# A change to a kernel

A Trainium2 kernel in raw Bass. Each change is traced through the code before it is run; then its result is given, and at the end why.

## The inputs

From the reference program:

~~~python
D_MODEL = 1024
BATCH = 1
SEQ = 512
DEPTH = 2
MLA_HEADS = 8
MLA_NOPE = 64
MLA_ROPE = 32
MLA_V = 64
Q_LORA = 256
KV_LORA = 256
DIFF_HEADS = 4
DIFF_D = 64
D_FF = 4 * D_MODEL
MLA_WIDTH = MLA_HEADS * MLA_V
DIFF_WIDTH = DIFF_HEADS * 2 * DIFF_D
D_MIX = MLA_WIDTH + DIFF_WIDTH
OFF_CQ = 0
OFF_CKV = OFF_CQ + Q_LORA
OFF_KR = OFF_CKV + KV_LORA
OFF_DQ = OFF_KR + MLA_ROPE
OFF_DK = OFF_DQ + DIFF_HEADS * 2 * DIFF_D
OFF_DV = OFF_DK + DIFF_HEADS * 2 * DIFF_D
P_IN = OFF_DV + DIFF_HEADS * 2 * DIFF_D
Q_BLOCK = 128
ROPE_THETA = 10000.0
EPS = 1e-6
SUBLN_EPS = 1e-5
kernel_name = "hybrid_mla_diffattn_alibi_encoder"
_drawn_inputs = setup_inputs
def setup_inputs(seed: int = 0) -> dict:
    key = jax.random.key(seed)
    ks = jax.random.split(key, 18)
    f32 = jnp.float32
    L = DEPTH
    def w(k, shape, fan_in):
        return jax.random.normal(k, shape, f32) * (fan_in ** -0.5)
    def gain(k, shape):
        return 1.0 + 0.01 * jax.random.normal(k, shape, f32)
    return {
        "x": jax.random.normal(ks[0], (BATCH, SEQ, D_MODEL), f32),
        "w_in": w(ks[1], (L, D_MODEL, P_IN), D_MODEL),
        "g_mix": gain(ks[2], (L, D_MODEL)),
        "g_q": gain(ks[3], (L, Q_LORA)),
        "g_kv": gain(ks[4], (L, KV_LORA)),
        "w_uq": w(ks[5], (L, Q_LORA, MLA_HEADS * (MLA_NOPE + MLA_ROPE)), Q_LORA),
        "w_ukv": w(ks[6], (L, KV_LORA, MLA_HEADS * (MLA_NOPE + MLA_V)), KV_LORA),
        "lam_q1": 0.1 * jax.random.normal(ks[7], (L, DIFF_D), f32),
        "lam_k1": 0.1 * jax.random.normal(ks[8], (L, DIFF_D), f32),
        "lam_q2": 0.1 * jax.random.normal(ks[9], (L, DIFF_D), f32),
        "lam_k2": 0.1 * jax.random.normal(ks[10], (L, DIFF_D), f32),
        "g_sub": gain(ks[11], (L, 2 * DIFF_D)),
        "w_out": w(ks[12], (L, D_MIX, D_MODEL), D_MIX),
        "g_mlp": gain(ks[13], (L, D_MODEL)),
        "w_up": w(ks[14], (L, D_MODEL, D_FF), D_MODEL),
        "w_down": w(ks[15], (L, D_FF, D_MODEL), D_FF),
        "g_final": gain(ks[16], (D_MODEL,)),
    }
def setup_inputs(seed=0):
    import zlib
    import numpy as np
    out = dict(_drawn_inputs(seed))
    spreads = {}
    factors = {'g_mix': 5.301,
     'g_q': 8.0,
     'g_kv': 8.0,
     'lam_q2': 4.606,
     'g_sub': 26.975,
     'g_mlp': 5.051,
     'g_final': 32.244}
    for name, (base, spread) in spreads.items():
        noise = np.random.default_rng([zlib.crc32(name.encode()), seed]).standard_normal(out[name].shape)
        drawn = base * np.exp(spread * noise) if base else spread * noise
        out[name] = __import__('jax').numpy.asarray(drawn.astype(out[name].dtype))
    for name, factor in factors.items():
        out[name] = (out[name] * factor).astype(out[name].dtype)
    return out
~~~

## The kernel

This version passes the check below. Parts that the changes do not touch are left out, as marked.

~~~python
import math
from contextlib import ExitStack
import concourse.bass as bass
from concourse import mybir
F32 = mybir.dt.float32
F32R = mybir.dt.float32r
ALU = mybir.AluOpType
ACT = mybir.ActivationFunctionType
AX_X = mybir.AxisListType.X
P = 128
SEQ, D_MODEL, DEPTH = 512, 1024, 2
KD = D_MODEL // P
TT = SEQ // P
MLA_HEADS, NOPE, ROPE, MLA_V = 8, 64, 32, 64
LORA = 256
KC = LORA // P
DIFF_HEADS, DIFF_D = 4, 64
D_FF = 4 * D_MODEL
QK = NOPE + ROPE
DIFF_W = DIFF_HEADS * 2 * DIFF_D
OFF_CQ, OFF_CKV, OFF_KR = 0, LORA, 2 * LORA
OFF_DQ = OFF_KR + ROPE
OFF_DK = OFF_DQ + DIFF_W
OFF_DV = OFF_DK + DIFF_W
P_IN = OFF_DV + DIFF_W
EPS, SUBLN_EPS = 1e-6, 1e-5
ROPE_THETA = 10000.0
FC = 4
CHUNKS = D_FF // (FC * P)
BLK = 1024
NEGD = SEQ + (TT - 1) * P
C_TABQ, C_TABK, C_NEGD = 0, SEQ, 2 * SEQ
C_SIGN = C_NEGD + NEGD
C_INIT = C_SIGN + DEPTH
C_GSC = C_INIT + DEPTH
C_W = C_GSC + DEPTH
G_MIX, G_MLP = 0, DEPTH * KD
G_FINAL = 2 * DEPTH * KD
G_Q = G_FINAL + KD
G_KV = G_Q + DEPTH * KC
G_SUB = G_KV + DEPTH * KC
G_ROWS = G_SUB + DEPTH
SLOPES = [2.0 ** (-8.0 * (h + 1) / DIFF_HEADS) for h in range(DIFF_HEADS)]
DSTEPS = DIFF_HEADS * TT
MSTEPS = MLA_HEADS * TT
STEPS = DSTEPS + MSTEPS
LATENT_USES = ["cq0", "cq1", "ckv0", "ckv1", "kr"]
HEAD_USES = [f"{d}{g}" for g in range(DIFF_HEADS) for d in ("dk", "dq")]
FIRST_USES = HEAD_USES[:3]
def fillers():
    fill = {n: [] for n in range(STEPS)}
    fill[0].append(("dq1", range(0, KD)))
    for g in range(2, DIFF_HEADS):
        n = TT * (g - 2) + 1
        for use in (f"dk{g}", f"dq{g}"):
            fill[n].append((use, range(0, KD // 2)))
            fill[n + 1].append((use, range(KD // 2, KD)))
            n += 2
    for tt in range(TT):
        fill[DSTEPS - 7 + tt].append((f"v{tt}", range(KC)))
    fill[DSTEPS - 3] += [("kp0", range(KC)), ("q0", range(KC))]
    fill[DSTEPS - 2] += [("q1", range(KC))]
    for hd in range(MLA_HEADS - 2):
        n = DSTEPS + 1 + TT * hd
        if hd % 2 == 0:
            fill[n + 2].append((f"kp{hd // 2 + 1}", range(KC)))
        fill[n].append((f"q{hd + 2}", range(KC)))
    for j, (a, b) in enumerate(OUTD_STEPS):
        fill[a].append((f"outd{j}", range(0, 2)))
        fill[b].append((f"outd{j}", range(2, TT)))
    return fill
OUTD_STEPS = [(23, 24), (27, 28), (31, 32), (35, 36), (39, 40), (41, 42), (43, 44), (45, 46)]
FILL = fillers()
def ended(n):
    if n not in FILL:
        return []
    return [u for u, part in FILL[n] if part[-1] == {"o": TT, "d": KD}.get(u[0], KC) - 1]
FILL_USES = [u for n in range(STEPS) for u in ended(n)]
LAST_Q = f"q{MLA_HEADS - 1}"
HALVES = list(range(KD // 2, KD)) + list(range(KD // 2))
OUTM_USES = [f"outm{j}" for j in HALVES]
def mlp_order():
    order = [("up", 0)]
    for c in range(CHUNKS):
        if c + 1 < CHUNKS:
            order.append(("up", c + 1))
        order.append(("down", c))
    return order
MLP_USES = [f"{kind}{c}_{i}" for kind, c in mlp_order() for i in range(FC if kind == "up" else KD)]
EARLY_USES = LATENT_USES + FIRST_USES + FILL_USES
USES = EARLY_USES + OUTM_USES + MLP_USES
USE = {u: k for k, u in enumerate(USES)}
BANK = {}
for names, banks in ((EARLY_USES, (0, 1)), (OUTM_USES + MLP_USES, (0, 1, 2, 3))):
    for k, u in enumerate(names):
        BANK[u] = banks[k % len(banks)]
NTH = {}
BANK_USES = [0] * 4
# ... lines 99 to 101 left out
MISC = ["mix_c", "mix_b", "q_c", "q_b", "kv_c", "kv_b"]
# ... lines 103 to 105 left out
MISC_AT = {m: k for k, m in enumerate(MISC)}
BLOCKS = [(u, 0) for u in LATENT_USES] + [("dv", b) for b in range(TT)] + [(u, 0) for u in HEAD_USES]
# ... lines 108 to 111 left out
BLOCK_AT = {b: k for k, b in enumerate(BLOCKS)}
NBLK = len(BLOCKS)
STAGES = 2
RING = 4
SLOTS = RING + 1
OUTD_AT, OUTM_AT = BLOCK_AT[("outd", 0)], BLOCK_AT[("outm", 2)]
SLOT = [b % RING if b < OUTD_AT else
# ... lines 119 to 121 left out
STAGE = [b % STAGES for b in range(NBLK)]
assert (NBLK - OUTM_AT) % RING == 0
assert SLOT[BLOCK_AT[("ukv", 0)]] == RING - 1
def previous(b, slots=SLOT):
    before = [a for a in range(b) if slots[a] == slots[b]]
    if before:
        return before[-1]
    return max(a for a in range(NBLK) if slots[a] == slots[b]) - NBLK
CHAIN = 3 + DSTEPS
def trunk(nc, x, w_in, g_mix, g_q, g_kv, w_uq, w_ukv, lam_q1, lam_k1, lam_q2, lam_k2,
          g_sub, w_out, g_mlp, w_up, w_down, g_final, cst, out):
    at_byte = [16512]
    def place(name, shape, dt, at=None):
        size = 4 * int(math.prod(shape[1:]))
        if at is None:
            at = at_byte[0]
            at_byte[0] += -(-size // 32) * 32
        return nc.alloc_sbuf_tensor_at(name, shape, dt, offset=at)
# ... lines 140 to 151 left out
    q_hi = place("q_hi", [P, 2, SEQ], F32R, region + 16 * kb)
    q_lo = place("q_lo", [P, 2, SEQ], F32R, region + 20 * kb)
# ... lines 154 to 173 left out
    tmp_y = place("tmp_y", [P, 2, SEQ], F32)
# ... lines 175 to 193 left out
    tabq = consts[:, C_TABQ:C_TABQ + SEQ]
    tabk = consts[:, C_TABK:C_TABK + SEQ]
    sign = consts[0:4, C_SIGN:C_SIGN + DEPTH]
    with ExitStack() as ctx:
        bank = [ctx.enter_context(nc.psum_tensor(f"bank{b}", [P, SEQ], F32)) for b in range(8)]
        MISC_BANK, SC_BANKS, TR_BANKS, DV_BANKS = bank[5], bank[2:5], bank[6:8], [bank[2], bank[3], bank[6], bank[7]]
        per_layer, counters = {}, []
        def counter(name, per):
            sem = ctx.enter_context(nc.semaphore(name))
            per_layer[id(sem)] = per
            counters.append(sem)
            return sem
        def once(name):
            return ctx.enter_context(nc.semaphore(name))
# ... lines 208 to 211 left out
        misc_done, misc_free = counter("misc_done", len(MISC)), counter("misc_free", len(MISC))
        u_hi_made, u_lo_made = counter("u_hi_made", 2 * KD), counter("u_lo_made", 2 * KD)
        sq_ready, ss_acc = counter("sq_ready", 2 * KD + 2 * KC), counter("ss_acc", 2 * KD + 2 * KC)
# ... lines 215 to 218 left out
        d_hi_made, d_lo_made = counter("d_hi_made", 2 * DIFF_HEADS), counter("d_lo_made", 2 * DIFF_HEADS)
        dv_done, dv_hi_made, dv_lo_made = (counter(n, TT) for n in ("dv_done", "dv_hi_made", "dv_lo_made"))
        v_hi_made, k_hi_made = counter("v_hi_made", TT), counter("k_hi_made", MLA_HEADS)
        qf_ready, q_hi_made, q_lo_made = (counter(n, MLA_HEADS) for n in ("qf_ready", "q_hi_made", "q_lo_made"))
# ... lines 223 to 227 left out
        o_half = counter("o_half", MLA_HEADS)
        o_hi_made, o_lo_made = counter("o_hi_made", KD), counter("o_lo_made", KD)
# ... lines 230 to 235 left out
        def val(sem, l, k):
            return (l + 1) * per_layer[id(sem)] + k
        def freed(use):
            return bank_free[BANK[use]]
        def read_out(l, use):
            return freed(use), val(freed(use), l, NTH[use] + 1)
        def taken(l, use):
            return freed(use), val(freed(use), l, NTH[use])
        def stream_ready(l, j):
            return read_out(l - 1, f"down{CHUNKS - 1}_{j}")
# ... lines 246 to 261 left out
        def staged(l, b):
            s = STAGE[b]
            return stage_full[s], (l * STAGE.count(s) + STAGE[:b].count(s) + 1) * 16
        def o_tile(n):
            if n < DIFF_HEADS:
                return dq_hi[:, n, :], dq_lo[:, n, :]
            return u_hi[:, n - DIFF_HEADS, :], u_low(n - DIFF_HEADS)
        def e_slot(t):
            return e_t[:, t, :] if t < 4 else e_x[:, t - 4, :]
        def u_low(k):
            return u_lo[:, (k + KD // 2) % KD, :]
        def layers(eng):
            return range(DEPTH)
        def cols(tile, base, l, per=1):
            return tile[:, bass.ds(l * per + base, 1)]
# ... lines 277 to 348 left out
            def power(l, m, k, dst):
                pool.wait_ge(misc_free, val(misc_free, l, m + 1))
                nc.gpsimd.tensor_tensor(dst[:, :], rc[:, :], mhalf[:, :], ALU.pow).then_inc(pow_done, 1)
# ... lines 352 to 360 left out
        def _(act):
# ... lines 362 to 371 left out
            def split(l, b):
                s, r = SLOT[b], STAGE[b]
                act.wait_ge(*staged(l, b))
                act.wait_ge(*block_used(l, previous(b)))
                hi, st, parts = block_parts(b)
                for d, f, n in parts:
                    last = nc.scalar.activation(hi(w_hi, s)[:, :, d:d + n], st(r)[:, :, f:f + n], ACT.Copy)
                last.then_inc(w_hi_made, 1)
            def square(l, n, src):
                act.wait_ge(ss_acc, val(ss_acc, l, n - 1))
                nc.scalar.activation(tmp_s[:, n % 2, :], src, ACT.Square).then_inc(sq_ready, 1)
            def exp_diff(l, e, i):
                act.wait_ge(sc_free, val(sc_free, l, e + 1))
                t = e % 6
                nc.scalar.activation(e_slot(t), e_slot(t), ACT.Exp, scale=-1.0, bias=nmx[:, t:t + 1],
                                     accum_out=rsum[:, t:t + 1]).then_inc(e_ready, 1)
            def t1(l, i):
                act.wait_ge(coef_ready, val(coef_ready, l, i + 1))
                t = 2 * (i % 3) + 1
                nc.scalar.activation(e_slot(t), e_slot(t), ACT.Copy, scale=coefs[:, t:t + 1]).then_inc(t1_ready, 1)
            def normalise(l, i):
                act.wait_ge(coef_ready, val(coef_ready, l, DSTEPS + i + 1))
                nc.scalar.activation(e_t[:, i % 4, :], e_t[:, i % 4, :], ACT.Copy, scale=coefs[:, i % 4:i % 4 + 1]
                                     ).then_inc(p_ready, 1)
            def exp_mla(l, i):
                act.wait_ge(mx_ready, val(mx_ready, l, i + 1))
                act.wait_ge(tr_done, val(tr_done, l, DSTEPS + i - 3))
                if i < 4:
                    act.wait_ge(tr_done, val(tr_done, l, DSTEPS))
                e = 2 * DSTEPS + i
                nc.scalar.activation(e_t[:, i % 4, :], SC_BANKS[e % 3][:, :], ACT.Exp, bias=nmx[:, i % 4:i % 4 + 1],
                                     accum_out=rsum[:, i % 4:i % 4 + 1]).then_inc(sc_free, 1)
            def hi_pt(l, n):
                act.wait_ge(tr_done, val(tr_done, l, n + 1))
                if n % TT == 0:
                    g = n // TT
                    act.wait_ge(misc_done, val(misc_done, l, MISC_AT[f"pv{g - 1}"] + 1 if g else 0))
                q = n % TT
                nc.scalar.activation(pt_hi[:, :, q * P:(q + 1) * P], TR_BANKS[n % 2].rearrange("p (k c) -> p k c", k=TT),
                                     ACT.Copy).then_inc(pt_hi_made, 1)
            def gen(l, use):
                if use[0] == "d":
                    i = HEAD_USES.index(use)
                    act.wait_ge(*read_out(l, use))
                    nc.scalar.activation((dq_hi if i % 2 else dk_hi)[:, i // 2, :], tmp_y[:, i % 2, :], ACT.Copy
                                         ).then_inc(d_hi_made, 1)
                    split(l, BLOCK_AT[(use, 0)] + RING)
                elif use[0] == "v":
                    tt = int(use[1:])
                    act.wait_ge(proj_done, val(proj_done, l, USE[use] + 1))
                    nc.scalar.activation(v_pack[:, tt, :, 0, :], bank[BANK[use]].rearrange("p (h c) -> p h c", h=MLA_HEADS),
                                         ACT.Copy).then_inc(v_hi_made, 1)
                elif use[0] == "k":
                    j = int(use[2:])
                    act.wait_ge(proj_done, val(proj_done, l, USE[use] + 1))
                    act.wait_ge(sc_done, val(sc_done, l, 2 * DSTEPS + max(0, TT * (2 * j - 2))))
                    if j == 1:
                        act.wait_ge(misc_done, val(misc_done, l, MISC_AT[f"pv{DIFF_HEADS - 1}"] + 1))
                    for p in range(2):
                        nc.scalar.activation(k_pack[0:NOPE, 2 * (j % 2) + p, 0, :],
                                             bank[BANK[use]][p * NOPE:(p + 1) * NOPE, :], ACT.Copy
                                             ).then_inc(k_hi_made, 1)
                elif use[0] == "q":
                    hd = int(use[1:])
                    act.wait_ge(qf_ready, val(qf_ready, l, hd + 1))
                    act.wait_ge(sc_done, val(sc_done, l, 2 * DSTEPS + max(0, TT * (hd - 1))))
                    nc.scalar.activation(q_hi[0:QK, hd % 2, :], tmp_y[0:QK, 0, :], ACT.Copy).then_inc(q_hi_made, 1)
            def pv_out(l, g):
                act.wait_ge(misc_done, val(misc_done, l, MISC_AT[f"pv{g}"] + 1))
                if g < DIFF_HEADS:
                    act.wait_ge(o_lo_made, val(o_lo_made, l, g))
                    nc.scalar.activation(tmp_s[:, 0, :], MISC_BANK[:, :], ACT.Copy)
                    nc.scalar.activation(tmp_s[:, 1, :], MISC_BANK[:, :], ACT.Square).then_inc(misc_free, 1)
                else:
                    act.wait_ge(misc_free, val(misc_free, l, MISC_AT[f"pv{g}"]))
                    nc.scalar.activation(tmp_s[0:MLA_V, 1, :], MISC_BANK[MLA_V:P, :], ACT.Copy).then_inc(o_half, 1)
            def o_split(l, n, t):
                if n < DIFF_HEADS:
                    act.wait_ge(misc_free, val(misc_free, l, MISC_AT[f"sub{n}_b"] + 1))
                else:
                    act.wait_ge(misc_free, val(misc_free, l, MISC_AT[f"pv{2 * n - DIFF_HEADS + 1}"] + 1))
                nc.scalar.activation(t[0], tmp_s[:, 0, :], ACT.Copy).then_inc(o_hi_made, 1)
# ... lines 454 to 456 left out
            for l in layers(act):
# ... lines 458 to 464 left out
                for k, use in enumerate(LATENT_USES):
# ... lines 466 to 470 left out
                    else:
                        act.wait_ge(*read_out(l, use))
                        square(l, KD + k, e_t[:, k, :])
                for b in range(TT):
# ... lines 475 to 519 left out
                for k, j in enumerate(HALVES):
                    if k % 2:
                        split(l, OUTM_AT + k // 2 + RING)
                    act.wait_ge(*read_out(l, f"outm{j}"))
                    square(l, KD + 2 * KC + k, h[:, j, :])
                    if k < KD // 2:
# ... lines 526 to 533 left out
                for kind, c in mlp_order():
                    for i in range(FC):
# ... lines 536 to 540 left out
                        if kind == "up":
                            act.wait_ge(hid_f, val(hid_f, l, f + 1))
                            if i == 0:
                                if c >= 2:
                                    act.wait_ge(proj_done, val(proj_done, l, USE[f"down{c - 2}_{KD - 1}"] + 1))
                            nc.scalar.activation(hid_hi[:, c % 2, i, :], tmp_y[:, 1, :], ACT.Copy).then_inc(hid_hi_made, 1)
                            f += 1
            for j in range(KD):
# ... lines 549 to 551 left out
        def _(dve):
            chain = [0]
            def link(l, ins):
                chain[0] += 1
                ins.then_inc(chain_done, 1)
                dve.wait_ge(chain_done, val(chain_done, l, chain[0]))
            def split(l, b):
                s, r = SLOT[b], STAGE[b]
                dve.wait_ge(w_hi_made, val(w_hi_made, l, b + 1))
                if BLOCKS[b][0] == "kr":
                    dve.wait_ge(*block_used(l, previous(b)))
                hi, st, parts = block_parts(b)
                for d, f, n in parts:
                    dst = (hi(w_hi, s)[:, :, 2 * ROPE + d:2 * ROPE + d + n] if BLOCKS[b][0] == "kr"
                           else hi(w_lo, s)[:, :, d:d + n])
                    last = nc.vector.tensor_tensor(dst, st(r)[:, :, f:f + n],
                                                   hi(w_hi, s)[:, :, d:d + n].bitcast(F32), ALU.subtract)
                last.then_inc(w_lo_made, 1)
            def add_square(l, n, first):
                dve.wait_ge(sq_ready, val(sq_ready, l, n + 1))
                if first:
                    nc.vector.tensor_copy(ss[:, :], tmp_s[:, n % 2, :]).then_inc(ss_acc, 1)
                else:
                    dve.wait_ge(ss_acc, val(ss_acc, l, n))
                    nc.vector.tensor_tensor(ss[:, :], ss[:, :], tmp_s[:, n % 2, :], ALU.add).then_inc(ss_acc, 1)
            def stat_col(l, m, count, eps):
                dve.wait_ge(misc_done, val(misc_done, l, m + 1))
                nc.vector.tensor_scalar(rc[:, :], MISC_BANK[:, 0:TT], 1.0 / count, eps, ALU.mult, ALU.add
                                        ).then_inc(misc_free, 1)
            def stat_diag(l, k, src):
                dve.wait_ge(pow_done, val(pow_done, l, k + 1))
                for tt in range(TT):
                    last = nc.vector.tensor_scalar(diag[:, tt, :], ident[:, :], src[:, tt:tt + 1], None, ALU.mult)
                last.then_inc(diag_ready, 1)
            def stat_row(l, m, dst):
                dve.wait_ge(misc_done, val(misc_done, l, m + 1))
                nc.vector.tensor_copy(dst, MISC_BANK[:, :]).then_inc(misc_free, 1)
                dve.wait_ge(misc_free, val(misc_free, l, m + 1))
            def ttr(l, e):
                i, m = divmod(e, 2)
                hd, qt = divmod(i, TT)
                dve.wait_ge(sc_done, val(sc_done, l, e + 1))
                dve.wait_ge(tr_done, val(tr_done, l, i - 2 if i >= 3 else 0))
                off = C_NEGD + (TT - 1 - qt) * P
                nc.vector.tensor_tensor_reduce(e_slot(e % 6), SC_BANKS[e % 3][:, :], consts[:, off:off + SEQ],
                                               -SLOPES[hd], 3.0e38, ALU.add, ALU.min, nmx[:, e % 6:e % 6 + 1]
                                               ).then_inc(sc_free, 1)
            def coef(l, i):
                t = 2 * (i % 3)
                dve.wait_ge(e_ready, val(e_ready, l, 2 * i + 2))
                link(l, nc.vector.reciprocal(coefs[:, t:t + 2], rsum[:, t:t + 2]))
                nc.vector.tensor_scalar(coefs[:, t + 1:t + 2], coefs[:, t + 1:t + 2], cols(lam_b, 0, l), None, ALU.mult
                                        ).then_inc(coef_ready, 1)
            def weights(l, i):
                t = 2 * (i % 3)
                dve.wait_ge(t1_ready, val(t1_ready, l, i + 1))
                nc.vector.scalar_tensor_tensor(out=e_slot(t), in0=e_slot(t), scalar=coefs[:, t:t + 1],
                                               in1=e_slot(t + 1), op0=ALU.mult, op1=ALU.subtract
                                               ).then_inc(w_ready, 1)
            def row_max(l, i):
                e = 2 * DSTEPS + i
                dve.wait_ge(sc_done, val(sc_done, l, e + 1))
                nc.vector.tensor_reduce(nmx[:, i % 4:i % 4 + 1], SC_BANKS[e % 3][:, :], AX_X, ALU.max, negate=True
                                        ).then_inc(mx_ready, 1)
            def inverse_sum(l, i):
                dve.wait_ge(sc_free, val(sc_free, l, 2 * DSTEPS + i + 1))
                nc.vector.reciprocal(coefs[:, i % 4:i % 4 + 1], rsum[:, i % 4:i % 4 + 1]).then_inc(coef_ready, 1)
            def lo_pt(l, n):
                q = n % TT
                dve.wait_ge(pt_hi_made, val(pt_hi_made, l, n + 1))
                piece = lambda t: t[:, :, q * P:(q + 1) * P]
                nc.vector.tensor_tensor(piece(pt_lo), TR_BANKS[n % 2].rearrange("p (k c) -> p k c", k=TT),
                                        piece(pt_hi).bitcast(F32), ALU.subtract).then_inc(pt_lo_made, 1)
            def gen(l, use):
                b = bank[BANK[use]]
                dve.wait_ge(proj_done, val(proj_done, l, USE[use] + 1))
                if use[0] == "d":
                    i = HEAD_USES.index(use)
                    if i % 2 == 0:
                        nc.vector.tensor_tensor(tmp_y[:, 0, :], b[:, :], rb[:, :], ALU.mult).then_inc(freed(use), 1)
                    else:
                        c = DIFF_D ** -0.5 / SLOPES[i // 2]
                        nc.vector.scalar_tensor_tensor(out=tmp_y[:, 1, :], in0=b[:, :], scalar=c, in1=rb[:, :],
                                                       op0=ALU.mult, op1=ALU.mult).then_inc(freed(use), 1)
                    dst, hi = (dq_lo, dq_hi) if i % 2 else (dk_lo, dk_hi)
                    dve.wait_ge(d_hi_made, val(d_hi_made, l, i + 1))
                    nc.vector.tensor_tensor(dst[:, i // 2, :], tmp_y[:, i % 2, :], hi[:, i // 2, :].bitcast(F32),
                                            ALU.subtract).then_inc(d_lo_made, 1)
                    split(l, BLOCK_AT[(use, 0)] + RING)
                elif use[0] == "o":
                    j = int(use[4:])
                    dve.wait_ge(sq_ready, val(sq_ready, l, j + 1))
                    nc.vector.tensor_tensor(h[:, j, :], h[:, j, :], b[:, :], ALU.add).then_inc(freed(use), 1)
                elif use[0] == "v":
                    tt = int(use[1:])
                    dve.wait_ge(v_hi_made, val(v_hi_made, l, tt + 1))
                    nc.vector.tensor_tensor(v_pack[:, tt, :, 1, :], b.rearrange("p (h c) -> p h c", h=MLA_HEADS),
                                            v_pack[:, tt, :, 0, :].bitcast(F32), ALU.subtract).then_inc(freed(use), 1)
                elif use[0] == "k":
                    j = int(use[2:])
                    for p in range(2):
                        dve.wait_ge(k_hi_made, val(k_hi_made, l, 2 * j + p + 1))
                        s = 2 * (j % 2) + p
                        last = nc.vector.tensor_tensor(k_pack[0:NOPE, s, 1, :], b[p * NOPE:(p + 1) * NOPE, :],
                                                       k_pack[0:NOPE, s, 0, :].bitcast(F32), ALU.subtract)
                    last.then_inc(freed(use), 1)
                else:
                    hd = int(use[1:])
                    nc.vector.tensor_tensor(tmp_y[0:QK, 0, :], b[0:QK, :], tabq[0:QK, :], ALU.mult)
                    nc.vector.tensor_tensor(tmp_y[NOPE:QK, 1, :], b[QK:P, :], tabq[QK:P, :], ALU.mult
                                            ).then_inc(freed(use), 1)
                    dve.wait_ge(*read_out(l, use))
                    nc.vector.tensor_tensor(tmp_y[NOPE:QK, 0, :], tmp_y[NOPE:QK, 0, :], tmp_y[NOPE:QK, 1, :], ALU.add
                                            ).then_inc(qf_ready, 1)
            def gen_q_low(l, hd):
                dve.wait_ge(q_hi_made, val(q_hi_made, l, hd + 1))
                nc.vector.tensor_tensor(q_lo[0:QK, hd % 2, :], tmp_y[0:QK, 0, :], q_hi[0:QK, hd % 2, :].bitcast(F32),
                                        ALU.subtract).then_inc(q_lo_made, 1)
            def o_low(l, n, t):
                dve.wait_ge(o_hi_made, val(o_hi_made, l, n + 1))
                nc.vector.tensor_tensor(t[1], tmp_s[:, 0, :], t[0].bitcast(F32), ALU.subtract
                                        ).then_inc(o_lo_made, 1)
            def pv_out(l, g):
                hd = g - DIFF_HEADS
                p = (hd % 2) * MLA_V
                dve.wait_ge(o_half, val(o_half, l, hd + 1))
                nc.vector.tensor_tensor(tmp_s[p:p + MLA_V, 0, :], MISC_BANK[0:MLA_V, :], tmp_s[0:MLA_V, 1, :], ALU.add
                                        ).then_inc(misc_free, 1)
            def stream_low(l, k, j):
                dve.wait_ge(u_hi_made, val(u_hi_made, l, KD + k + 1))
                nc.vector.scalar_tensor_tensor(out=u_low(j), in0=h[:, j, :], scalar=cols(g_cols, G_MLP + j, l, KD),
                                               in1=u_hi[:, j, :].bitcast(F32), op0=ALU.mult, op1=ALU.subtract
                                               ).then_inc(u_lo_made, 1)
            for j in range(KD):
                dve.wait_ge(xt_done, j + 1)
                nc.vector.tensor_copy(h[:, j, :], bank[j % 4][:, :]).then_inc(bank_free[j % 4], 1)
                if j == 0:
                    dve.wait_ge(gt_done, 1)
                    nc.vector.tensor_copy(g_cols[:, :], bank[6][:, 0:G_ROWS]).then_inc(gt_copied, 1)
            dve.wait_ge(g_in, 160)
            nc.vector.tensor_tensor_reduce(lam_r[:, 0, :], lam_r[:, 0, :], lam_r[:, 1, :], 1.0, 0.0, ALU.mult, ALU.add,
# ... lines 693 to 696 left out
            dve.wait_ge(lam_e, 2)
            nc.vector.tensor_scalar(lam_s[:, 2:2 + DEPTH], sign, lam_s[:, 1:2], None, ALU.mult).then_inc(lam_m, 1)
            dve.wait_ge(lam_m, 2)
            nc.vector.tensor_tensor(lam_b[:, :], bank[7][:, 0:DEPTH], consts[:, C_INIT:C_INIT + DEPTH], ALU.add
# ... lines 701 to 704 left out
            for l in layers(dve):
# ... lines 706 to 715 left out
                for k, use in enumerate(LATENT_USES):
                    b = bank[BANK[use]]
                    dve.wait_ge(proj_done, val(proj_done, l, USE[use] + 1))
                    if use != "kr":
                        nc.vector.tensor_tensor(e_t[:, k, :], b[:, :], rb[:, :], ALU.mult).then_inc(freed(use), 1)
                        if use == "cq1":
                            add_square(l, KD, True)
                            add_square(l, KD + 1, False)
                    else:
                        link(l, nc.vector.tensor_tensor(ck[0:2 * ROPE, :], tabk[0:2 * ROPE, :], rb[0:2 * ROPE, :], ALU.mult))
                        dve.wait_ge(kr_half, val(kr_half, l, 1))
                        nc.vector.tensor_tensor(krf[0:2 * ROPE, :], b[0:2 * ROPE, :], krf[0:2 * ROPE, :], ALU.add
                                                ).then_inc(freed(use), 1)
                        dve.wait_ge(*read_out(l, use))
                        link(l, nc.vector.tensor_tensor(krf[0:2 * ROPE, :], krf[0:2 * ROPE, :], ck[0:2 * ROPE, :], ALU.mult))
                        link(l, nc.vector.tensor_copy(ck[0:ROPE, :], krf[ROPE:2 * ROPE, :]))
# ... lines 732 to 739 left out
                for b in range(TT):
                    if b == 0:
                        stat_row(l, MISC_AT["q_b"], rb_c[:, :])
                        for t in range(KC):
                            nc.vector.scalar_tensor_tensor(out=e_t[:, t, :], in0=e_t[:, t, :],
                                                           scalar=cols(g_cols, G_Q + t, l, KC), in1=rb_c[:, :],
                                                           op0=ALU.mult, op1=ALU.mult).then_inc(c_ready, 1)
                    if b == 1:
                        stat_col(l, MISC_AT["kv_c"], LORA, EPS)
                        stat_diag(l, 2, rs)
                    if b == 2:
                        stat_row(l, MISC_AT["kv_b"], rb_c[:, :])
                        for t in range(KC, 2 * KC):
                            nc.vector.scalar_tensor_tensor(out=e_t[:, t, :], in0=e_t[:, t, :],
                                                           scalar=cols(g_cols, G_KV + t - KC, l, KC), in1=rb_c[:, :],
                                                           op0=ALU.mult, op1=ALU.mult).then_inc(c_ready, 1)
                    split(l, BLOCK_AT[("dv", b)] + RING)
                    if b in (1, 2):
                        for t in (0, 1) if b == 1 else (2, 3):
                            dve.wait_ge(c_hi_made, val(c_hi_made, l, t + 1))
                            nc.vector.tensor_tensor(c_lo[:, t, :], e_t[:, t, :], c_hi[:, t, :].bitcast(F32), ALU.subtract
                                                    ).then_inc(c_lo_made, 1)
                for tt in range(TT):
                    dve.wait_ge(dv_hi_made, val(dv_hi_made, l, tt + 1))
                    nc.vector.scalar_tensor_tensor(out=dv_lo[:, tt, :], in0=DV_BANKS[tt][:, :], scalar=rs_mix[:, tt:tt + 1],
                                                   in1=dv_hi[:, tt, :].bitcast(F32), op0=ALU.mult, op1=ALU.subtract
                                                   ).then_inc(dv_lo_made, 1)
                for use in FIRST_USES:
                    gen(l, use)
                for n in range(STEPS + 5):
                    if 0 < n <= DSTEPS:
                        coef(l, n - 1)
                    if n < DSTEPS:
                        ttr(l, 2 * n)
                        ttr(l, 2 * n + 1)
                    elif n == DSTEPS:
                        weights(l, n - 1)
                        row_max(l, 0)
                    elif n <= STEPS:
# ... lines 779 to 781 left out
                    g, r = divmod(n - 8, TT)
                    if r == 0 and 0 <= g < DIFF_HEADS:
                        stat_col(l, MISC_AT[f"sub{g}_c"], 2 * DIFF_D, SUBLN_EPS)
                    if r == 0 and DIFF_HEADS <= g < DIFF_HEADS + MLA_HEADS - 1:
                        pv_out(l, g)
                    if 0 < n < DSTEPS:
                        weights(l, n - 1)
                    if 3 <= n < STEPS + 3:
                        lo_pt(l, n - 3)
                    if n in (DSTEPS - 2, DSTEPS + 3):
                        for p in (0, 1) if n == DSTEPS - 2 else (2, 3):
                            dve.wait_ge(krb_hi_made, val(krb_hi_made, l, p + 1))
                            nc.vector.tensor_tensor(k_pack[NOPE:QK, p, 1, :], krf[NOPE:QK, :],
                                                    k_pack[NOPE:QK, p, 0, :].bitcast(F32), ALU.subtract
                                                    ).then_inc(krb_lo_made, 1)
                    for use in ended(n - 1):
                        gen(l, use)
                        if use[0] == "q":
                            gen_q_low(l, int(use[1:]))
                    if r == 0 and 0 <= g < DIFF_HEADS:
                        stat_diag(l, 3 + g, rs)
                    if r == 2 and 0 <= g < DIFF_HEADS:
                        dve.wait_ge(misc_done, val(misc_done, l, MISC_AT[f"sub{g}_b"] + 1))
                        nc.vector.scalar_tensor_tensor(out=tmp_s[:, 0, :], in0=tmp_s[:, 0, :], scalar=cols(gsl, 0, l),
                                                       in1=MISC_BANK[:, :], op0=ALU.mult, op1=ALU.mult
                                                       ).then_inc(misc_free, 1)
                        o_low(l, g, o_tile(g))
                    if r == 1 and g >= DIFF_HEADS and (g - DIFF_HEADS) % 2 == 1 and g < DIFF_HEADS + MLA_HEADS - 1:
                        hd = g - DIFF_HEADS
                        o_low(l, DIFF_HEADS + hd // 2, o_tile(DIFF_HEADS + hd // 2))
                    if n in OUT_SPLITS:
                        split(l, OUT_SPLITS[n])
                pv_out(l, DIFF_HEADS + MLA_HEADS - 1)
                o_low(l, KD - 1, o_tile(KD - 1))
                for k, j in enumerate(HALVES):
                    use = f"outm{j}"
                    dve.wait_ge(proj_done, val(proj_done, l, USE[use] + 1))
                    nc.vector.tensor_tensor(h[:, j, :], h[:, j, :], bank[BANK[use]][:, :], ALU.add).then_inc(freed(use), 1)
                    if k % 2:
                        split(l, OUTM_AT + k // 2 + RING)
                    add_square(l, KD + 2 * KC + k, k == 0)
                    if k < KD // 2:
                        dve.wait_ge(*read_out(l, use))
                        stream_low(l, k, j)
                for k, j in list(enumerate(HALVES))[KD // 2:]:
# ... lines 827 to 832 left out
                for kind, c in mlp_order():
                    for i in range(FC):
                        if kind == "up":
                            use = f"up{c}_{i}"
                            dve.wait_ge(proj_done, val(proj_done, l, USE[use] + 1))
                            nc.vector.tensor_tensor(tmp_y[:, 0, :], bank[BANK[use]][:, :], rb[:, :], ALU.mult
                                                    ).then_inc(freed(use), 1)
                            dve.wait_ge(*read_out(l, use))
                            nc.vector.scalar_tensor_tensor(out=tmp_y[:, 1, :], in0=tmp_y[:, 0, :], scalar=0.0,
                                                           in1=tmp_y[:, 0, :], op0=ALU.max, op1=ALU.mult
                                                           ).then_inc(hid_f, 1)
                            f += 1
                        else:
                            for j in (2 * i, 2 * i + 1):
                                use = f"down{c}_{j}"
                                dve.wait_ge(proj_done, val(proj_done, l, USE[use] + 1))
                                nc.vector.tensor_tensor(h[:, j, :], h[:, j, :], bank[BANK[use]][:, :], ALU.add
                                                        ).then_inc(freed(use), 1)
                        if b + RING < NBLK:
                            split(l, b + RING)
# ... lines 853 to 855 left out
                        if kind == "up":
                            dve.wait_ge(hid_hi_made, val(hid_hi_made, l, f))
                            nc.vector.tensor_tensor(hid_lo[:, c % 2, i, :], tmp_y[:, 1, :], hid_hi[:, c % 2, i, :].bitcast(F32),
                                                    ALU.subtract).then_inc(hid_lo_made, 1)
                assert chain[0] == CHAIN, chain[0]
            for j in range(KD):
# ... lines 862 to 865 left out
            for j in range(KD):
                if j >= 2:
                    dve.wait_ge(yt_done, j - 1)
                nc.vector.scalar_tensor_tensor(out=tmp_y[:, j % 2, :], in0=h[:, j, :],
                                               scalar=g_cols[:, G_FINAL + j:G_FINAL + j + 1],
                                               in1=rb[:, :], op0=ALU.mult, op1=ALU.mult).then_inc(y_ready, 1)
                if j:
                    dve.wait_ge(yt_done, j)
# ... lines 874 to 879 left out
        def _(pe):
            def three(acc, terms, first, last):
                for t, ((a_hi, a_lo), (b_hi, b_lo)) in enumerate(terms):
                    for m, (a, b) in enumerate(((a_hi, b_hi), (a_hi, b_lo), (a_lo, b_hi))):
                        mm = nc.tensor.matmul(acc, a, b, start=first and t == 0 and m == 0,
                                              stop=last and t == len(terms) - 1 and m == 2)
                return mm
            def wtile(s, k, w=P):
                return w_hi[:, s, k * w:(k + 1) * w], w_lo[:, s, k * w:(k + 1) * w]
            def u(k):
                return u_hi[:, k, :], u_low(k)
            def stat_c(l, m, src=None):
                pe.wait_ge(misc_free, val(misc_free, l, m))
                for tt in range(TT):
                    mm = nc.tensor.matmul(MISC_BANK[:, tt:tt + 1], (ss[:, tt * P:(tt + 1) * P] if src is None
                                                                   else src[:, tt * P:(tt + 1) * P]),
                                          ones[:, 0:1], start=True, stop=True)
                mm.then_inc(misc_done, 1)
            def stat_b(l, m, k):
                pe.wait_ge(diag_ready, val(diag_ready, l, k + 1))
                pe.wait_ge(misc_free, val(misc_free, l, m))
                nc.tensor.matmul(MISC_BANK[:, :], ones[:, :], diag.rearrange("p t c -> p (t c)"), start=True, stop=True
                                 ).then_inc(misc_done, 1)
            def scores(l, n):
                if n < DSTEPS:
                    hd, qt = divmod(n, TT)
                    if qt == 0:
                        pe.wait_ge(d_lo_made, val(d_lo_made, l, 2 * hd + 2))
                    for m in range(2):
                        e = 2 * n + m
# ... lines 910 to 914 left out
                else:
                    hd, qt = divmod(n - DSTEPS, TT)
                    e = 2 * DSTEPS + n - DSTEPS
                    if qt == 0:
                        pe.wait_ge(q_lo_made, val(q_lo_made, l, hd + 1))
                        pe.wait_ge(krb_lo_made, val(krb_lo_made, l, 2 if hd < 2 else 4))
                        pe.wait_ge(*read_out(l, f"kp{hd // 2}"))
                    pe.wait_ge(sc_free, val(sc_free, l, e - 2))
                    b = hd % 2
                    three(SC_BANKS[e % 3][:, :],
                          [((q_hi[0:QK, b, qt * P:(qt + 1) * P], q_lo[0:QK, b, qt * P:(qt + 1) * P]),
                            (k_pack[0:QK, hd % 4, 0, :], k_pack[0:QK, hd % 4, 1, :]))], True, True).then_inc(sc_done, 1)
            def turn(l, n):
                t = 2 * (n % 3) if n < DSTEPS else (n - DSTEPS) % 4
                if n < DSTEPS:
                    pe.wait_ge(w_ready, val(w_ready, l, n + 1))
                else:
                    pe.wait_ge(p_ready, val(p_ready, l, n - DSTEPS + 1))
                pe.wait_ge(pt_lo_made, val(pt_lo_made, l, n - 1))
                for kt in range(TT):
                    mm = nc.tensor.transpose(TR_BANKS[n % 2][:, kt * P:(kt + 1) * P], e_slot(t)[:, kt * P:(kt + 1) * P],
                                             ident[:, :])
                mm.then_inc(tr_done, 1)
            def values(l, g):
# ... lines 939 to 947 left out
                if hd == 0:
                    for tt in range(TT):
                        pe.wait_ge(*read_out(l, f"v{tt}"))
                for kt in range(TT):
                    for pt in (pt_hi, pt_lo):
# ... lines 953 to 955 left out
            def block_ready(l, b):
                return (w_hi_made, val(w_hi_made, l, b + 1)), (w_lo_made, val(w_lo_made, l, b + 1))
            def head_sum(l, use, part):
                high, low = block_ready(l, BLOCK_AT[(use, 0)])
                pe.wait_ge(*high)
                pe.wait_ge(*low)
                pe.wait_ge(*taken(l, use))
                for t in part:
                    mm = three(bank[BANK[use]][:, :], [(wtile(SLOT[BLOCK_AT[(use, 0)]], t), u(t))], t == 0, t == KD - 1)
                if part[-1] == KD - 1:
                    mm.then_inc(proj_done, 1)
            def out_sum(l, use, part):
# ... lines 968 to 973 left out
                for t in part:
                    n = t if name == "outd" else DIFF_HEADS + t
                    pe.wait_ge(o_lo_made, val(o_lo_made, l, n + 1))
                    w = tuple(x[:, s, t * 256 + (j % 2) * P:t * 256 + (j % 2 + 1) * P] for x in (w_hi, w_lo))
                    mm = three(bank[BANK[use]][:, :], [(w, o_tile(n))], t == 0, t == TT - 1)
# ... lines 979 to 1002 left out
            pe.wait_ge(g_in, 160)
            nc.tensor.transpose(bank[6][:, 0:G_ROWS], g_rows[0:G_ROWS, :], ident[0:G_ROWS, 0:G_ROWS]).then_inc(gt_done, 1)
            for j in range(KD):
                pe.wait_ge(x_in, 32)
# ... lines 1007 to 1146 left out
OUT_SPLITS = dict(zip((19, 30, 37, 39, 41, 43, 45, 48), range(OUTD_AT, OUTM_AT + TT)))
_INS = ["x", "w_in", "g_mix", "g_q", "g_kv", "w_uq", "w_ukv", "lam_q1", "lam_k1", "lam_q2", "lam_k2",
# ... lines 1149 to 1169 left out
def kernel(**inputs):
# ... lines 1171 to 1175 left out
    for name in _INS:
        a = np.ascontiguousarray(inputs[name])
        arrays[f"in_{name}"] = a
        args.append(nc.dram_tensor(f"in_{name}", a.shape, mybir.dt.from_np(a.dtype), kind="ExternalInput").ap())
    c = shape_constants(np)
    arrays["in_cst"] = c
    args.append(nc.dram_tensor("in_cst", c.shape, F32, kind="ExternalInput").ap())
    args.append(nc.dram_tensor("out_0", (1, SEQ, D_MODEL), F32, kind="ExternalOutput").ap())
# ... lines 1184 to 1187 left out
~~~

## The check

Each version is built for the chip and then run in the instruction-level simulator with its race detector on. The run must end, and the outputs must be finite and agree with the reference within bounds. A version can fail by a data race, a semaphore race, a deadlock, NaN or inf, wrong values, a read of memory that it has not written, or a refusal by the build. The simulator fills memory that was never written with NaN and refuses most reads of bytes that still belong to an earlier tile.

## Change 1, to the kernel above

~~~diff
--- before.py
+++ after.py
@@ -46,18 +46,17 @@
 STEPS = DSTEPS + MSTEPS
 LATENT_USES = ["cq0", "cq1", "ckv0", "ckv1", "kr"]
 HEAD_USES = [f"{d}{g}" for g in range(DIFF_HEADS) for d in ("dk", "dq")]
-FIRST_USES = HEAD_USES[:3]
+FIRST_USES = HEAD_USES[:4]
 def fillers():
     fill = {n: [] for n in range(STEPS)}
-    fill[0].append(("dq1", range(0, KD)))
     for g in range(2, DIFF_HEADS):
-        n = TT * (g - 2) + 1
+        n = TT * (g - 2)
         for use in (f"dk{g}", f"dq{g}"):
             fill[n].append((use, range(0, KD // 2)))
             fill[n + 1].append((use, range(KD // 2, KD)))
             n += 2
     for tt in range(TT):
-        fill[DSTEPS - 7 + tt].append((f"v{tt}", range(KC)))
+        fill[DSTEPS - 8 + tt].append((f"v{tt}", range(KC)))
     fill[DSTEPS - 3] += [("kp0", range(KC)), ("q0", range(KC))]
     fill[DSTEPS - 2] += [("q1", range(KC))]
     for hd in range(MLA_HEADS - 2):
@@ -627,21 +626,35 @@
                 dve.wait_ge(proj_done, val(proj_done, l, USE[use] + 1))
                 if use[0] == "d":
                     i = HEAD_USES.index(use)
+                    dve.wait_ge(d_lo_made, val(d_lo_made, l, max(0, i - 1)))
                     if i % 2 == 0:
                         nc.vector.tensor_tensor(tmp_y[:, 0, :], b[:, :], rb[:, :], ALU.mult).then_inc(freed(use), 1)
                     else:
                         c = DIFF_D ** -0.5 / SLOPES[i // 2]
                         nc.vector.scalar_tensor_tensor(out=tmp_y[:, 1, :], in0=b[:, :], scalar=c, in1=rb[:, :],
                                                        op0=ALU.mult, op1=ALU.mult).then_inc(freed(use), 1)
+                elif use[0] == "o":
+                    j = int(use[4:])
+                    dve.wait_ge(sq_ready, val(sq_ready, l, j + 1))
+                    nc.vector.tensor_tensor(h[:, j, :], h[:, j, :], b[:, :], ALU.add).then_inc(freed(use), 1)
+                elif use[0] == "q":
+                    dve.wait_ge(d_lo_made, val(d_lo_made, l, 2 * DIFF_HEADS))
+                    dve.wait_ge(q_lo_made, val(q_lo_made, l, int(use[1:])))
+                    nc.vector.tensor_tensor(tmp_y[0:QK, 0, :], b[0:QK, :], tabq[0:QK, :], ALU.mult)
+                    nc.vector.tensor_tensor(tmp_y[NOPE:QK, 1, :], b[QK:P, :], tabq[QK:P, :], ALU.mult
+                                            ).then_inc(freed(use), 1)
+                    dve.wait_ge(*read_out(l, use))
+                    nc.vector.tensor_tensor(tmp_y[NOPE:QK, 0, :], tmp_y[NOPE:QK, 0, :], tmp_y[NOPE:QK, 1, :], ALU.add
+                                            ).then_inc(qf_ready, 1)
+            def gen_low(l, use):
+                b = bank[BANK[use]]
+                if use[0] == "d":
+                    i = HEAD_USES.index(use)
                     dst, hi = (dq_lo, dq_hi) if i % 2 else (dk_lo, dk_hi)
                     dve.wait_ge(d_hi_made, val(d_hi_made, l, i + 1))
                     nc.vector.tensor_tensor(dst[:, i // 2, :], tmp_y[:, i % 2, :], hi[:, i // 2, :].bitcast(F32),
                                             ALU.subtract).then_inc(d_lo_made, 1)
                     split(l, BLOCK_AT[(use, 0)] + RING)
-                elif use[0] == "o":
-                    j = int(use[4:])
-                    dve.wait_ge(sq_ready, val(sq_ready, l, j + 1))
-                    nc.vector.tensor_tensor(h[:, j, :], h[:, j, :], b[:, :], ALU.add).then_inc(freed(use), 1)
                 elif use[0] == "v":
                     tt = int(use[1:])
                     dve.wait_ge(v_hi_made, val(v_hi_made, l, tt + 1))
@@ -655,18 +668,11 @@
                         last = nc.vector.tensor_tensor(k_pack[0:NOPE, s, 1, :], b[p * NOPE:(p + 1) * NOPE, :],
                                                        k_pack[0:NOPE, s, 0, :].bitcast(F32), ALU.subtract)
                     last.then_inc(freed(use), 1)
-                else:
+                elif use[0] == "q":
                     hd = int(use[1:])
-                    nc.vector.tensor_tensor(tmp_y[0:QK, 0, :], b[0:QK, :], tabq[0:QK, :], ALU.mult)
-                    nc.vector.tensor_tensor(tmp_y[NOPE:QK, 1, :], b[QK:P, :], tabq[QK:P, :], ALU.mult
-                                            ).then_inc(freed(use), 1)
-                    dve.wait_ge(*read_out(l, use))
-                    nc.vector.tensor_tensor(tmp_y[NOPE:QK, 0, :], tmp_y[NOPE:QK, 0, :], tmp_y[NOPE:QK, 1, :], ALU.add
-                                            ).then_inc(qf_ready, 1)
-            def gen_q_low(l, hd):
-                dve.wait_ge(q_hi_made, val(q_hi_made, l, hd + 1))
-                nc.vector.tensor_tensor(q_lo[0:QK, hd % 2, :], tmp_y[0:QK, 0, :], q_hi[0:QK, hd % 2, :].bitcast(F32),
-                                        ALU.subtract).then_inc(q_lo_made, 1)
+                    dve.wait_ge(q_hi_made, val(q_hi_made, l, hd + 1))
+                    nc.vector.tensor_tensor(q_lo[0:QK, hd % 2, :], tmp_y[0:QK, 0, :], q_hi[0:QK, hd % 2, :].bitcast(F32),
+                                            ALU.subtract).then_inc(q_lo_made, 1)
             def o_low(l, n, t):
                 dve.wait_ge(o_hi_made, val(o_hi_made, l, n + 1))
                 nc.vector.tensor_tensor(t[1], tmp_s[:, 0, :], t[0].bitcast(F32), ALU.subtract
@@ -766,6 +772,7 @@
                                                    ).then_inc(dv_lo_made, 1)
                 for use in FIRST_USES:
                     gen(l, use)
+                    gen_low(l, use)
                 for n in range(STEPS + 5):
                     if 0 < n <= DSTEPS:
                         coef(l, n - 1)
@@ -788,16 +795,16 @@
                         weights(l, n - 1)
                     if 3 <= n < STEPS + 3:
                         lo_pt(l, n - 3)
-                    if n in (DSTEPS - 2, DSTEPS + 3):
-                        for p in (0, 1) if n == DSTEPS - 2 else (2, 3):
+                    for use in ended(n - 2):
+                        gen_low(l, use)
+                    if n in (DSTEPS - 1, DSTEPS + 4):
+                        for p in (0, 1) if n == DSTEPS - 1 else (2, 3):
                             dve.wait_ge(krb_hi_made, val(krb_hi_made, l, p + 1))
                             nc.vector.tensor_tensor(k_pack[NOPE:QK, p, 1, :], krf[NOPE:QK, :],
                                                     k_pack[NOPE:QK, p, 0, :].bitcast(F32), ALU.subtract
                                                     ).then_inc(krb_lo_made, 1)
                     for use in ended(n - 1):
                         gen(l, use)
-                        if use[0] == "q":
-                            gen_q_low(l, int(use[1:]))
                     if r == 0 and 0 <= g < DIFF_HEADS:
                         stat_diag(l, 3 + g, rs)
                     if r == 2 and 0 <= g < DIFF_HEADS:
@@ -805,12 +812,13 @@
                         nc.vector.scalar_tensor_tensor(out=tmp_s[:, 0, :], in0=tmp_s[:, 0, :], scalar=cols(gsl, 0, l),
                                                        in1=MISC_BANK[:, :], op0=ALU.mult, op1=ALU.mult
                                                        ).then_inc(misc_free, 1)
+                    if r == 3 and 0 <= g < DIFF_HEADS:
                         o_low(l, g, o_tile(g))
                     if r == 1 and g >= DIFF_HEADS and (g - DIFF_HEADS) % 2 == 1 and g < DIFF_HEADS + MLA_HEADS - 1:
                         hd = g - DIFF_HEADS
                         o_low(l, DIFF_HEADS + hd // 2, o_tile(DIFF_HEADS + hd // 2))
-                    if n in OUT_SPLITS:
-                        split(l, OUT_SPLITS[n])
+                    if n - 1 in OUT_SPLITS:
+                        split(l, OUT_SPLITS[n - 1])
                 pv_out(l, DIFF_HEADS + MLA_HEADS - 1)
                 o_low(l, KD - 1, o_tile(KD - 1))
                 for k, j in enumerate(HALVES):
~~~

### Trace

**Step 1. Hunks in order.**
- `FIRST_USES` grows from three head uses to four. `dq1` leaves `fill[0]`, the `dk2`..`dq3` fills move one step earlier, and so do `v0`..`v3`. PSUM banks 0 and 1 and the `w_hi`/`w_lo` slots are involved.
- DVE `gen` keeps the part that reads the projection. It gains waits on `d_lo_made` and `q_lo_made`, and the low halves move to a new `gen_low`.
- The old `else` branch and `gen_q_low` become the q branches of `gen` and `gen_low`. They use `tmp_y`, `q_lo`, `qf_ready`, `q_lo_made`.
- The FIRST_USES loop calls both functions.
- In the step loop `gen_low` runs for `ended(n - 2)`, and the `krb_lo` work moves from n=14 and 19 to 15 and 20.
- `o_low` for the differential heads moves from r==2 to r==3, and the DVE out splits move one step later.

**Step 2. Fill table by hand (DSTEPS=16, STEPS=48).**
dk2 takes steps 0,1; dq2 2,3; dk3 4,5; dq3 6,7. v0..v3 take 8..11. kp0 and q0 stay at 13 and q1 at 14. Then q2 17, kp1 19, q3 21, outd0 23-24, q4 25, kp2 27, outd1 27-28, q5 29, outd2 31-32, q6 33, kp3 35, outd3 35-36, q7 37.
The order in EARLY_USES is unchanged, since dq1 was the first filler. So `BANK` and `NTH` do not change: dk0 1, dq0 0, dk1 1, dq1 0, dk2 1, ..., dq3 0, v0 1, v1 0, v2 1, v3 0, kp0 1, q0 0, q1 1.

**Step 3. Is any use dropped or handled twice?**
`ended(-1)` and `ended(-2)` return []. The loop reaches n=52, while the last fill ends at 46, so each filled use gets one `gen` and one `gen_low`. The o uses match only `gen`; v and kp only wait in `gen`. Nothing is lost.

**Step 4. Does `tmp_y` get overwritten before its low half is read?**
For d use i the slot is i%2. `gen` waits for `d_lo_made` at i-1, the count after use i-2. At dk3, i=6, the count 5 comes from dk2's `gen_low` at n=3, while dk3's `gen` is at n=6. That low read itself follows `d_hi_made`, so ACT's read is covered too.
For q0 the wait is all 8 d lows, the last (dq3) at n=9. For q1 the wait is `q_lo_made` 1. At n=15 `gen_low(q0)` precedes `gen(q1)` in the text, so the wait can be met, and q0's ACT read is ordered through `q_hi_made`. Closed by `dve.wait_ge(q_lo_made, val(q_lo_made, l, int(use[1:])))`.

**Step 5. Weight splits.**
`split(l, BLOCK_AT[(use, 0)] + RING)` still runs in block order, so `w_lo_made` counts blocks in sequence. Head blocks start at 9, so dk2 is 13 and splits block 17; dk3 is 15 and splits block 19 at n=7; dq3 splits block 20 at n=9. Formerly dk3's `gen` fell at n=7 and dq3's at 9. The one-step-earlier fill cancels the later low, so these deadlines are as before; v0 is the one user that comes a step earlier, at 8. `block_parts` and `block_used` are left out; the moved code alters neither.

**Step 6. Bank release: does any fill need a release too late?**
v and kp free their bank only in `gen_low`, two steps after the fill.
- v0 (8) frees at DVE 10; v2 fills at 10. v1 frees at 11; v3 fills at 11. v2 frees at 12; kp0 fills at 13. v3 frees at 13; q0 fills at 13.
- kp0 (13, bank 1) frees at DVE 15; q1 fills bank 1 at step 14.
- kp1 (19) frees at 21; outd0 starts at 23. kp2 (27) frees at 29; q5 fills at 29. kp3 (35) frees at 37; q7 fills at 37.
For its bank, only q1 needs a DVE iteration whose number exceeds its fill step. DVE 15 begins with `coef(14)`, then `ttr(30)` and `ttr(31)`, which need scores(15). If TensorE issued scores(15) after fill 14, there would be a cycle.

**Step 7. Does TensorE issue scores(15) before fill 14?**
The TensorE step loop is left out, but a printed line answers this. ACT `gen` for kp0 waits `sc_done` at `2 * DSTEPS + max(0, TT * (2 * j - 2))`, which for j=0 is 32, that is, scores(15) finished. The passing kernel also released kp0 only after `k_hi_made`, and q1 already waited for that release. So scores(15) must precede the q1 fill there, and this change prints no edit to that order. The feared cycle through scores does not form.

**Step 8. What else stands in DVE 15 before the release?**
`ttr(30)` waits `tr_done` 13, thus turn(12). `lo_pt(12)` needs the same turn. `weights(14)` needs t1 on ACT. Turn(12) needs `w_ready` 13, given at DVE 13, and `pt_lo_made` 11, given by `lo_pt(10)` at DVE 13. So turn(12) is able to run before fill 14. Whether TensorE's queue places it there is in the left-out loop. The passing code proves only turn(11) before scores(15), through `sc_free` 29 and `ttr(28)`. Turn(12) after fill 14 would close a cycle; turn(12) before fill 14 would not. This stays a residual risk.

**Step 9. First latent score, n=16.**
scores(16) wants `q_lo_made` 1, `krb_lo_made` 2 and kp0's release. All are produced in DVE 15, which needs only scores(15). No later scores are needed, so there is no cycle. scores(20) needs q1's low at DVE 16. scores(24) needs kp1's release at 21 and krb 4 at 20. In ACT, q2's hi waits for `sc_done` 36, that is scores(19); its low now waits at DVE 19 instead of 18, which is looser.

**Step 10. `o_low` and `tmp_s`.**
For g=0 it moves from n=10 to 11, for g=3 from 22 to 23. ACT's next `pv_out` waits `o_lo_made` at g before overwriting `tmp_s[:, 0, :]`, so g=1..3 are ordered. For g=4 ACT writes slot 1 only, and DVE writes slot 0 at n=24, after its own `o_low(3)` in its strict FIFO. outd0's second part at step 24 needs `o_lo_made` 4, given at 23. Closed.

**Step 11. Out splits.**
Keys 19, 30, ..., 48 now act at 20, 31, ..., 49, all inside the loop. outd0 needs its block at 23. If a block serves two outputs (the 256-wide slices suggest so), outd2 at 31 needs the split at DVE 31, whose scores are at or before that step. `out_sum` is partly left out. No earlier DVE iteration depends on that fill.

**Step 12. Races and operands.**
The moved operations keep their operands, so engines and memories stay legal. v and kp's low reads still precede the `freed` increment. `q_lo` is written after `q_hi_made`, itself after the `sc_done` wait, so TensorE's reads of the older head are finished. Each counter that the moved operations raise keeps its incrementing engine and its order.

**Step 13. Weighing.**
No race, stale read or wrong value is found. The riskiest new dependency is kp0's bank, released at DVE 15 and needed by the q1 fill at 14. ACT's `sc_done` 32 wait shows that scores(15) is already ahead of it, while turn(12)'s place is unseen. The forecast is a pass, with a deadlock as the leading alternative.

Verdict before the run: it passes the check (chance of passing: 63 in 100).

### Result

The version failed with a data race.

~~~text
RaceCondition: Single-core race (core 0)
WRITE(tmp_s_78) without proper synchronization with prior op READ(tmp_s_78) which is DVE instruction #321, but this WRITE is only synchronized with DVE instructions through #318.
Prior Instruction I-3323 : DVE TensorTensor wait:S[o_hi_made]>=12 out=[dt.float32r@dq_lo_53_set+1536:[[2048, 128], [1, 512]]] in=[dt.float32@tmp_s_78_set:[[1024, 128], [1, 512]], dt.float32@dq_hi_52_set+1536:[[2048, 128], [1, 512]]] op=AluOpType.subtract  update:S[o_lo_made]++1
Current Instruction I-3329 : DVE TensorTensor wait:S[o_half]>=9 out=[dt.float32@tmp_s_78_set:[[1024, 64], [1, 512]]] in=[dt.float32@bank5_set:[[512, 64], [1, 512]], dt.float32@tmp_s_78_set+512:[[1024, 64], [1, 512]]] op=AluOpType.add  update:S[misc_free]++1
~~~

## Trying a fix

The message names DVE's read in `o_low(3)` (I-3323, DVE #321; `o_hi_made` 12 = 8 + 4 in layer 0) and the write of `tmp_s[0:64, 0, :]` in DVE's `pv_out` for g=4 (I-3329, `o_half` 9 = 8 + 1). Moving `o_low` to `r == 3` puts that read at n=23, just before the write at n=24. The write is synchronized only through #318: `o_half` does not prove that #321 completed, and queue order is no completion wait. ACT's g=4 branch has no `o_lo_made` wait. A repair must make DVE await the prior low read before slot 0 is reused. For hd this is `o_lo_made` at `DIFF_HEADS + hd // 2`, covering the later pairs too. Waiting in `pv_out` guards the writer and keeps the delayed `o_low`.

~~~diff
--- before.py
+++ after.py
@@ -681,4 +681,5 @@
                 hd = g - DIFF_HEADS
                 p = (hd % 2) * MLA_V
+                dve.wait_ge(o_lo_made, val(o_lo_made, l, DIFF_HEADS + hd // 2))
                 dve.wait_ge(o_half, val(o_half, l, hd + 1))
                 nc.vector.tensor_tensor(tmp_s[p:p + MLA_V, 0, :], MISC_BANK[0:MLA_V, :], tmp_s[0:MLA_V, 1, :], ALU.add
~~~

At hd=0 the new wait asks for layer count 4, given by `o_low(3)` at n=23. At hd=2, 4 and 6 it asks for 5, 6 and 7, each given by an `o_low` earlier in DVE's program; odd heads repeat the preceding count. It therefore adds no deadlock and closes the read before the write. The remaining risk is a hidden fault in later steps, such as the delayed out splits against left-out TensorE order, or aliasing. A pass is more likely. Chance of passing: 77 in 100.

The patched version passed the check.

The run confirms that the added wait satisfies the race check and that no second fault was hidden behind it in the simulator; the patched version was not run on a chip. The patch cures the fault. It keeps `o_low` at `r == 3` and the rest of the change. For odd heads the wait repeats a count that DVE has already awaited, and the waits for the later pairs were not tested alone. No other printed place needs the same repair.

## Why change 1 failed

The message shows the rule: an earlier VectorE read must be covered by a wait or an explicit drain before VectorE overwrites the bytes. In the passing kernel `o_low(3)` ended n=22, ahead of all the work of n=23; waits that cover an operation of that step likely covered the read as well. Harm on a chip is unclear: the Trainium skill's VectorE page measures a stale same-engine read-after-write, while this is a write after a read.

The trace in hindsight. Step 10 reached the exact pair and closed it wrongly: "DVE writes slot 0 at n=24, after its own `o_low(3)` in its strict FIFO." It took queue order as completion order. Following `o_half` back leads to ACT's latent branch and its waits for `misc_done` and `misc_free`. For g=4 the `misc_free` count is reached by DVE's `misc_free` increment at n=22, before `o_low(3)`. What stands behind `misc_done` is partly in left-out lines of `values`, so the printed code offers no wait that covers the read, and the message confirms that there is none. Step 13's "No race" repeats the error.

Step 5 also errs in calling v0 the one user that comes a step earlier: the `dk2`..`dq3` fills and v0 to v3 (from 9..12 to 8..11) all move one step earlier, as steps 1 and 2 show.

The deadlock held open in steps 8 and 13 did not occur: the patched version keeps those lines, adds only a wait, and ran to the end.

To carry over. When a read is moved later on VectorE, find the next write of the same buffer on that engine and, unless an explicit drain stands between them, follow the waits that VectorE has passed by then back to a semaphore raised by that read or by a later VectorE compute instruction; queue order does not satisfy this race check.
